# A change to a kernel

A Trainium2 kernel in raw Bass. Each change is traced through the code before it is run; then its result is given, and at the end why.

## The inputs

From the reference program:

~~~python
D_MODEL = 1024
BATCH = 1
SEQ = 256
DEPTH = 2
CHUNK = 64
N_A_LAYERS = DEPTH // 2
N_B_LAYERS = DEPTH - N_A_LAYERS
EPS = 1e-6
MA_HEADS = 8
MA_QK = 64
MA_V = D_MODEL // MA_HEADS
MA_CONV = 4
MA_QK_COLS = 2 * MA_HEADS * MA_QK
MA_PROJ = MA_QK_COLS + 2 * D_MODEL + 2 * MA_HEADS
SB_HEADS = 16
SB_DIM = D_MODEL // SB_HEADS
SB_BLOCK = 128
PEER_HEADS = 8
PEER_NKEYS = 128
PEER_EXPERTS = PEER_NKEYS * PEER_NKEYS
PEER_QDIM = 256
PEER_TOPK = 16
PEER_BLOCK = 128
PLE_DIM = 256
N_MIXERS = 2
D_FF = 2816
FFN_HALF = 0.5
MLA_HEADS = 16
MLA_Q_RANK = 512
MLA_KV_RANK = 256
MLA_NOPE = 64
MLA_ROPE = 32
MLA_V = 64
ROPE_THETA = 10000.0
FOX_HEADS = 16
FOX_HEAD_DIM = 64
Q_BLOCK = 128
N_MLA_LAYERS = (DEPTH + N_MIXERS - 1) // N_MIXERS
N_FOX_LAYERS = DEPTH // N_MIXERS
_drawn_inputs = setup_inputs
def setup_inputs(seed=0):
    out = dict(first_inputs(seed))
    for name, value in second_inputs(seed + 1).items():
        if name != "x":
            out[name + "_2"] = value
    return out
def setup_inputs(seed=0):
    import zlib
    import numpy as np
    out = dict(_drawn_inputs(seed))
    spreads = {}
    factors = {'ada_b': 3.315,
     'norm_mix_g': 6.409,
     'norm_ffn_g': 4.495,
     'ma_hnorm_g': 7.991,
     'kv_ada_b': 8.0,
     'kv_norm_g': 8.0,
     'k_norm_g': 8.0,
     'sb_q_norm_g': 8.0,
     'mla_g_q_lat_2': 3.612,
     'mla_g_qn_2': 3.76,
     'mla_g_kn_2': 3.477,
     'fox_g_qn_2': 3.949,
     'fox_g_kn_2': 3.056,
     'g_ple_2': 5.648}
    for name, (base, spread) in spreads.items():
        noise = np.random.default_rng([zlib.crc32(name.encode()), seed]).standard_normal(out[name].shape)
        drawn = base * np.exp(spread * noise) if base else spread * noise
        out[name] = __import__('jax').numpy.asarray(drawn.astype(out[name].dtype))
    for name, factor in factors.items():
        out[name] = (out[name] * factor).astype(out[name].dtype)
    return out
~~~

## The kernel

This version passes the check below. Parts that the changes do not touch are left out, as marked.

~~~python
import math
from contextlib import ExitStack
import numpy as np
import concourse.bass as bass
from concourse import mybir
F32 = mybir.dt.float32
F32R = mybir.dt.float32r
I32 = mybir.dt.int32
U32 = mybir.dt.uint32
ALU = mybir.AluOpType
ACT = mybir.ActivationFunctionType
AX = mybir.AxisListType
P = 128
S = 256
NT = S // P
D = 1024
KD = D // P
TW = 512
# ... lines 19 to 31 left out
RING = 6
UNIT = 2 * TW
PAIRS = 3
# ... lines 35 to 37 left out
def build(nc, d):
    ctx = ExitStack()
    with ctx:
        def sb(name, shape, dt=F32):
            return ctx.enter_context(nc.sbuf_tensor("sb_" + name, shape, dt))
        def sem(name):
            return ctx.enter_context(nc.semaphore(name))
        X = sb("x", [P, NT, D])
        H = sb("h", [P, NT, D])
        xt_at = nc.sbuf_base
        XT = (sb("xT_hi", [P, KD, S], F32R), sb("xT_lo", [P, KD, S], F32R))
        XTF = nc.alloc_sbuf_tensor_at("sb_xT_whole", [P, 2 * KD * S], F32, offset=xt_at)
        MOD = sb("mod", [P, 6 * D])
        GAIN = sb("gain", [P, 2, D])
        w_at = nc.sbuf_base
        W = sb("w", [P, RING, UNIT])
        WL = nc.alloc_sbuf_tensor_at("sb_w_lo", [P, RING, UNIT], F32R, offset=w_at)
        wh_at = nc.sbuf_base
# ... lines 56 to 62 stand in the diff
        before = sb("before", [P, P])
        upto = sb("upto", [P, P])
        causal = sb("causal", [P, S])
        zrow = sb("zrow", [P, TW])
        iota16 = sb("iota16", [P, 16])
        eps = sb("eps", [P, 1])
        ccol = sb("ccol", [P, KD])
        ss = sb("ss", [P, 64])
        rms = sb("rms", [P, 64])
        rs = sb("rs", [P, 64])
        unread = sb("unread", [P, 1])
        small = sb("small", [P, 256])
        bias8 = sb("bias8", [16, 2])
        bias16 = sb("bias16", [16, 1])
        posi = sb("posi", [P, NT], I32)
        rope_int = sb("rope_int", [P, NT * ROPE // 2], I32)
        r_freq_own = sb("rope_freq", [P, ROPE // 2])
        ARENA = 18432
        arena_at = nc.sbuf_base
        A = sb("arena", [P, ARENA])
        AR = nc.alloc_sbuf_tensor_at("sb_arena_r", [P, ARENA], F32R, offset=arena_at)
        PS = ctx.enter_context(nc.psum_tensor("ps", [P, 8, TW], F32))
        def part(start, *shape, of=None):
            n = int(np.prod(shape))
            assert start + n <= ARENA, (start, shape)
            v = (A if of is None else of)[:, start:start + n]
            if len(shape) == 2:
                v = v.rearrange("p (a b) -> p a b", b=shape[1])
            elif len(shape) == 3:
                v = v.rearrange("p (a b c) -> p a b c", b=shape[1], c=shape[2])
            elif len(shape) == 4:
                v = v.rearrange("p (a b c e) -> p a b c e", b=shape[1], c=shape[2], e=shape[3])
            return v
        GATE0 = XTF[:, 0:D]
        KVMOD = XTF[:, KD * S:KD * S + 2 * D]
        STAGES = []
        def stage(kind, **kw):
            kw["kind"] = kind
# ... lines 101 to 107 left out
        def turn(jobs, decay=False, fetched=0):
            stage("turn", jobs=jobs, decay=decay, fetched=fetched)
        def linear(name, kc, tiles, width, out, fetch=None):
# ... lines 111 to 118 left out
        def copy_to(dst, width=TW):
# ... lines 120 to 129 left out
                stage("topk", layer=0, weights="ada_w1", bias="ada_b1", tiles=16)
# ... lines 131 to 137 left out
        stage("ada", weights="ada_w0", bias="ada_b0", tiles=12, dst=MOD, scales=(1, 4))
# ... lines 139 to 183 left out
        linear("mla_w_in", KD, 2, 400, copy_to(a_z, 400))
# ... lines 185 to 190 left out
        stage("rope", parts=(a_q, a_k))
# ... lines 192 to 195 left out
        turn([(lambda t, k: H[:, t, k * P:(k + 1) * P], KD, P, XT)])
        linear("mla_w_o", KD, 2, TW, residual(None))
# ... lines 198 to 203 left out
        linear("fox_w_in", KD, 6, TW, copy_to(f_z))
# ... lines 205 to 210 left out
        turn([(lambda t, k: H[:, t, k * P:(k + 1) * P], KD, P, XT)])
        linear("fox_w_o", KD, 2, TW, residual(None))
# ... lines 213 to 222 left out
        w_loaded = [sem(f"w_loaded{q}") for q in range(RING)]
        unit_used = sem("unit_used")
        hi_ready = sem("hi_ready")
        lo_ready = sem("lo_ready")
        names = ["bank_ready", "bank_free0", "bank_free1", "rms_ready", "h_ready", "sq_ready", "sum_ready", "scaled_ready",
                 "turned", "turned_taken0", "turned_taken1",
                 "gates_in", "log_in", "log_out", "scan_ready", "rowsT_ready", "rows_taken", "floor_ready",
                 "decay_spread", "exponent_ready", "exp_ready", "scores_ready", "scores_taken", "probs_ready", "pv_ready",
                 "pv_taken", "soft_ready", "between_ready", "max_ready", "probsT_ready",
                 "probsT_taken0", "probsT_taken1", "conv_ready",
# ... lines 233 to 239 stand in the diff
        def counts(st):
# ... lines 241 to 247 stand in the diff
                n = (4 if isinstance(st["dst"], tuple) else 2) * st["tiles"]
                c = dict(bank_ready=3 * st["tiles"], turned_taken0=n, turned_taken1=n)
            elif k == "gates":
                c = dict(gates_in=1, log_in=1, log_out=1)
                if st["groups"] == 2:
                    c.update(scan_ready=1, rowsT_ready=1, rows_taken=1, floor_ready=1)
            elif k == "norm":
                g = NT * -(-st["width"] // (4 * P))
                c = dict(rms_ready=NT, h_ready=NT, turned=g, turned_taken0=g, turned_taken1=g)
            elif k == "turn":
                g = sum(NT * -(-j[1] // 4) for j in st["jobs"])
                n = g if isinstance(st["jobs"][0][3], tuple) else g // 2
                c = dict(turned=g, turned_taken0=n, turned_taken1=n)
            elif k == "headnorm":
                n = len(st["sides"])
                c = dict(sq_ready=NT * n, sum_ready=NT * n, rms_ready=n, scaled_ready=n - 1)
            elif k == "conv":
                c = dict(conv_ready=8)
            elif k == "mlstm":
                c = dict(decay_spread=MH, exponent_ready=MH, exp_ready=MH, scores_ready=MH, probs_ready=MH,
                         pv_ready=MH, pv_taken=MH)
# ... lines 269 to 276 stand in the diff
                         weights_ready=n // BATCH, diag_ready=n, indices_staged=NT * PH, mixed=1)
                if st["layer"] == 1:
                    c.update(top_shifted=1, top_exp=1, picked=1)
            elif k == "stick":
                n = SH // HG
                c = dict(scores_ready=n, scores_taken=n, soft_ready=n, log_in=n, between_ready=n, exponent_ready=n, exp_ready=n,
                         probs_ready=n, pv_ready=n, pv_taken=n)
            elif k == "softmax":
                n = AH // HG
                c = dict(scores_ready=n, scores_taken=n, max_ready=n, exp_ready=n, probsT_ready=3 * n, probsT_taken0=2 * n,
                         probsT_taken1=n, pv_ready=n, pv_taken=n)
            elif k == "ffn":
                c = dict(hidden_silu=FB, hidden_raw=FB, hidden_hi=FB, hidden_ready=FB, mixed=1)
            elif k == "rope":
                c = dict(angles_ready=1, sines_ready=1)
# ... lines 292 to 298 stand in the diff
        split_before = 0
        for st in STAGES:
            base.append(dict(running))
            for n_, v_ in counts(st).items():
                running[n_] += v_
            st["unit0"] = units_before
            st["units"] = {"ada": st.get("tiles", 0) * KD // 2, "topk": st.get("tiles", 0) * KD // 2, "linear": st.get("tiles", 0) * st.get("kc", 0) // 2,
                           "linearT": st.get("tiles", 0) * KD // 2, "gates": st.get("groups", 0), "subkeys": 1,
                           "ffn": 3 * FB}.get(st["kind"], 0)
            st["floats"] = {"linear": 2 * st.get("width", 0), "subkeys": 2 * PK}.get(st["kind"], UNIT)
            units_before += st["units"]
# ... lines 310 to 316 stand in the diff
                after_["split_before"] = min(AHEAD, after_["units"])
        def at(st, name, n=0):
            return base[st["n"]][name] + n
        def enter(eng, st):
            if st["n"]:
                eng.wait_ge(stage_done, 4 * st["n"])
# ... lines 323 to 325 left out
        def picking(tiles, score, cand, hot, rest):
# ... lines 327 to 336 left out
            return dict(tiles=tiles, score=score, cand=cand, hot=hot,
# ... lines 338 to 349 left out
        PICK_LATE = picking((1,), four(XTF[:, 0:2048], 16, PK), four(XTF[:, 2048:4096], PH, PTOP * PTOP),
                            WHF[:, 0:2048].rearrange("p (h a b) -> p h a b", a=PTOP, b=PTOP), WHF[:, 2048:4096])
# ... lines 352 to 406 left out
        def used(pos, turn=0):
            return RING + pos + 1 + turn * RING
        def split_hi(act, st, q, turn=0):
            if isinstance(q, int) and q < st.get("split_before", 0):
                return
            upper_part(act, st, q, turn)
        def upper_part(act, st, q, turn=0):
            pos, n = st["unit0"] + q, st["floats"]
            act.wait_ge(w_loaded[pos % RING], (turn + pos // RING + 1) * 16)
            nc.scalar.activation(WH[:, pos % RING, 0:n], W[:, pos % RING, 0:n], ACT.Copy).then_inc(hi_ready, 1)
        def split_lo(dve, st, q, turn=0):
            if isinstance(q, int) and q < st.get("split_before", 0):
                return
            lower_part(dve, nc.vector, st, q, turn)
        def lower_part(eng, e, st, q, turn=0):
            pos, n = st["unit0"] + q, st["floats"]
            eng.wait_ge(hi_ready, st["split0"] + q + 1 + turn * RING)
            e.tensor_tensor(WL[:, pos % RING, 0:n], W[:, pos % RING, 0:n],
                            WH[:, pos % RING, 0:n].bitcast(F32), ALU.subtract).then_inc(lo_ready, 1)
        block = ctx.enter_context(nc.Block())
        @block.sync
        def _(sp):
            sp.dma_start(X[:, :, :], d["x"]).then_inc(inputs_loaded, 16)
            def load(st, n, pos, turn):
                sp.wait_ge(unit_used, turn * RING + pos + 1)
                src = d[st["weights"]][n] if isinstance(n, int) else \
                    d[st["weights"]][bass.ds(n, 1)].rearrange("a p n -> (a p) n")
                sp.dma_start(W[:, pos % RING, 0:st["floats"]], src).then_inc(w_loaded[pos % RING], 16)
            for st in STAGES:
                units, pos = st["units"], st["unit0"]
                turns = units // RING if units >= 2 * RING else 0
                if turns:
                    with sp.Fori(0, turns) as i:
                        for q in range(RING):
                            load(st, i * RING + q, pos + q, i)
                for q in range(turns * RING, units):
                    load(st, q, pos + q, 0)
            sp.wait_ge(stage_done, 4 * len(STAGES))
            sp.dma_start(d["out"], X[:, :, :]).then_inc(stored, 16)
            sp.wait_ge(stored, 16)
        @block.gpsimd
        def _(pool):
            pool.memset(ident[:, :], 0.0)
# ... lines 450 to 460 stand in the diff
                               base=0, pattern=[[-1, P]], channel_multiplier=1)
            pool.affine_select(out=before[:, :], in_=ones[:, :], compare_op=ALU.is_gt, fill=0.0,
                               base=0, pattern=[[1, P]], channel_multiplier=-1)
            pool.affine_select(out=upto[:, :], in_=ones[:, :], compare_op=ALU.is_ge, fill=0.0,
                               base=0, pattern=[[1, P]], channel_multiplier=-1)
# ... lines 466 to 468 left out
            pool.drain().then_inc(SEM["outgoing_free"], PAIRS)
            def gather(st):
                u_dram, v_dram = d[f"peer_u{st['layer']}"], d[f"peer_v{st['layer']}"]
                n0 = st["gather0"] * NT * PSLOTS
                def claim(name, count):
                    pool.wait_ge(SEM[name], count)
                    pool.sem_inc(SEM["claimed"], 1)
                def fetch(t, i, e):
                    m = n0 + t * PSLOTS + i * PTOP
                    pool.tensor_copy(STAGED[:, e, :], EXPERT[:, t, bass.ds(i * PTOP, PTOP)]
                                     ).then_inc(SEM["indices_staged"], 1)
                    claim("indices_staged", at(st, "indices_staged", t * PH + 1) + i)
                    for ab in range(2):
                        for ring, table, free, loaded in ((UROWS, u_dram, "expert_free", u_loaded),
                                                          (VROWS, v_dram, "mix_free", v_loaded)):
                            for q in range(BATCH):
                                claim(free, m + ab * BATCH + q + 1)
                                pool.indirect_dma_start(
                                    ring[:, q, :], None, table,
                                    bass.IndirectOffsetOnAxis(ap=STAGED[:, e, ab * BATCH + q:ab * BATCH + q + 1],
                                                              axis=0)).then_inc(loaded[q], 16)
                for t in range(NT):
                    if t == 1 and st["layer"] == 1:
                        pool.wait_ge(SEM["picked"], at(st, "picked", 1))
                    with pool.Fori(0, PH // 2) as i:
                        for e in range(2):
                            fetch(t, i * 2 + e, e)
            def headnorm(st):
# ... lines 497 to 499 left out
                for t in range(NT):
                    x = heads_of(st["sides"][0][0], t, heads * hd).rearrange("p (h e) -> p h e", e=hd)
                    pool.tensor_tensor(x, x, GAIN[:, k % 2, 0:hd].unsqueeze(1).to_broadcast([P, heads, hd]), ALU.mult)
            def topk(st):
                def take(j, lap, dst):
                    pool.wait_ge(SEM["bank_free0"], at(st, "bank_free0", j + 1) + lap)
                    pool.tensor_tensor(dst, dst, OUTGOING[:, j % PAIRS, :], ALU.add
                                       ).then_inc(SEM["outgoing_free"], 1)
                own = 6 * D // TW
                pool.wait_ge(bias_loaded, 16 * 4)
                with pool.Fori(0, own // PAIRS) as i:
                    for j in range(PAIRS):
                        take(j, i * PAIRS, MOD[:, bass.ds(i * (PAIRS * TW) + j * TW, TW)])
                for j in range(own, st["tiles"]):
                    take(j, 0, KVMOD[:, (j - own) * TW:(j - own + 1) * TW])
            for st in STAGES:
                enter(pool, st)
                if st["kind"] == "gather":
                    gather(st)
                elif st["kind"] == "topk" and "tiles" in st:
                    topk(st)
                elif st["kind"] == "headnorm" and len(st["sides"]) == 2:
                    headnorm(st)
                elif st.get("decay") and st["kind"] == "turn":
                    pool.memset(f_qT[FOX_D:FOX_D + 1, :, :], 1.0)
                elif st.get("next"):
                    for q in range(st["next"]["split_before"]):
                        lower_part(pool, nc.gpsimd, st["next"], q)
                leave(pool)
        def ffn_schedule(eng, unit, hidden):
# ... lines 530 to 532 left out
            with eng.Fori(0, (FB - 2) // 2) as i:
# ... lines 534 to 538 left out
            hidden(FB - 1, 0)
        @block.tensor
        def _(pe):
            mm, tr = nc.tensor.matmul, nc.tensor.transpose
            pe.wait_ge(consts_ready, 1)
            pe.drain().then_inc(unit_used, RING)
# ... lines 545 to 552 stand in the diff
                return WH[:, pos % RING, :], WL[:, pos % RING, :]
            def moving(st, q, turn, lhs, kc, width, halves, free):
                per = kc // 2
                for u in range(per):
                    w = [x[:, 0:2 * width].rearrange("p (k n) -> p k n", n=width)
                         for x in unit_of(st, q * per + u, turn)]
                    for t in range(halves):
                        if u == 0 and free is not None:
                            pe.wait_ge(SEM[f"bank_free{t}"], at(st, f"bank_free{t}", q - PAIRS + 1) + free)
                        for k in range(2):
                            for n, (a, b) in enumerate(PASSES):
                                ins = mm(PS[:, 2 * (q % PAIRS) + t, 0:width], lhs(a, 2 * u + k, t), w[b][:, k, :],
                                         start=u + k + n == 0, stop=u == per - 1 and k == 1 and n == 2)
                        if t == halves - 1:
                            ins.then_inc(unit_used, 1)
                        elif u == per - 1:
                            ins.then_inc(SEM["bank_ready"], 1)
            def linear(st):
# ... lines 571 to 612 stand in the diff
                        w = [x.rearrange("p (k n) -> p k n", n=TW) for x in unit_of(st, j * KD // 2 + u)]
                        for b in range(4):
                            n = 4 * j + b
                            if u == 0 and n >= 8:
                                if isinstance(st["dst"], tuple):
                                    pe.wait_ge(SEM["turned_taken1"], at(st, "turned_taken1", n - 7))
# ... lines 619 to 621 left out
                            for k in range(2):
                                for m, (a, c) in enumerate(PASSES):
                                    ins = mm(PS[:, n % 8, 0:S], w[c][:, k, b * P:(b + 1) * P], XT[a][:, 2 * u + k, :],
                                             start=u + k + m == 0, stop=u == KD // 2 - 1 and k == 1 and m == 2)
                            if b == 3:
                                ins.then_inc(unit_used, 1)
                            elif u == KD // 2 - 1:
                                ins.then_inc(SEM["bank_ready"], 1)
            def gates(st):
                groups = st["groups"]
                for g in range(groups):
                    w = [x.rearrange("p (k n) -> p k n", n=P) for x in unit_of(st, g)]
                    for k in range(KD):
                        for n, (a, c) in enumerate(PASSES):
                            ins = mm(PS[:, g, 0:S], w[c][:, k, :], XT[a][:, k, :], start=k + n == 0,
                                     stop=k == KD - 1 and n == 2)
                    ins.then_inc(unit_used, 1)
# ... lines 639 to 644 left out
            def transposes(st, jobs):
                n = 0
                for src, chunks, width, _ in jobs:
                    for t in range(NT):
                        if st["kind"] == "norm":
# ... lines 650 to 694 left out
            def subkeys(st):
                keep_warm(8)
                w = [x[:, 0:2 * PK].rearrange("p (k n) -> p k n", n=PK) for x in unit_of(st, 0)]
                for t in range(NT):
                    for b in range(16):
# ... lines 700 to 702 left out
                        if b % 4 == 3:
                            ins.then_inc(unit_used if t * 4 + b // 4 == 7 else SEM["bank_ready"], 1)
            def gather(st):
# ... lines 706 to 708 left out
                for t in range(NT):
                    with pe.Fori(0, PH) as i:
                        for ab in range(2):
                            for q in range(BATCH):
                                n = t * PSLOTS + ab * BATCH + q
                                pe.wait_ge(v_loaded[q], 16 * ((m0 + n) // BATCH + 1) + 32 * i)
                                pe.wait_ge(SEM["diag_ready"], at(st, "diag_ready", n + 1) + PTOP * i)
# ... lines 716 to 721 left out
                ins.then_inc(SEM["mixed"], 1)
# ... lines 723 to 804 left out
            def ffn(st):
                for b in range(4):
                    mm(PS[:, 4 + b, :], zrow[:, 0:P], zrow[:, :], start=True, stop=False, skip_group_check=True)
                def gate_up(q, f, turn, lap):
                    for a in range(2):
# ... lines 810 to 814 left out
                        ins.then_inc(unit_used, 1)
                def down(q, f, turn, lap):
                    pe.wait_ge(SEM["hidden_ready"], at(st, "hidden_ready", f + 1) + lap)
# ... lines 818 to 824 left out
                    ins.then_inc(unit_used, 1)
# ... lines 826 to 835 left out
                ins.then_inc(SEM["mixed"], 1)
            parts = dict(ada=ada, topk=topk, norm=norm, headnorm=headnorm, linear=linear, linearT=linearT,
# ... lines 838 to 845 left out
        def _(act):
# ... lines 847 to 850 left out
            act.dma_start(ccol[:, :], d["c"]).then_inc(bias_loaded, 16)
# ... lines 852 to 858 left out
            f(ccol[:, :], ccol[:, :], ACT.Silu).then_inc(SEM["sines_ready"], 1)
            act.drain().then_inc(SEM["diag_ready"], 1)
            def load_table(func):
                f(unread[:, :], eps[:, :], func)
            def linear(st):
# ... lines 864 to 868 left out
                for j in range(st["tiles"]):
                    for q in range((j + 1) * per, min((j + 2) * per, st["units"])):
                        split_hi(act, st, q)
                    for t in range(NT):
                        what, dst, *_ = st["out"](t, j)
                        if what in ("sigmoid", "copy by ACT") or (what == "copy" and t == 0):
                            if t == 0:
                                act.wait_ge(SEM["bank_ready"], at(st, "bank_ready", j + 1))
                            else:
                                act.wait_ge(unit_used, used(st["unit0"] + (j + 1) * per - 1))
# ... lines 879 to 883 left out
            def linearT(st):
# ... lines 885 to 887 left out
                for j in range(st["tiles"]):
                    for q in range(4 * j + 4, min(4 * j + 8, st["units"])):
                        split_hi(act, st, q)
                    for b in range(0, 4, 1 if parts_ else 2):
                        n = 4 * j + b
                        if b == 3:
                            act.wait_ge(unit_used, used(st["unit0"] + 4 * j + 3))
# ... lines 895 to 904 left out
            def gates(st):
# ... lines 906 to 908 left out
                act.wait_ge(unit_used, used(st["unit0"] + st["groups"] - 1))
# ... lines 910 to 921 left out
            def taken(st, jobs):
                n = 0
                for _, chunks, width, dst in jobs:
                    for t in range(NT):
                        for c0 in range(0, chunks, 4):
                            if n % 2 == 0 or isinstance(dst, tuple):
                                c1 = min(c0 + 4, chunks)
                                act.wait_ge(SEM["turned"], at(st, "turned", n + 1))
                                f((dst[0] if isinstance(dst, tuple) else dst)[0:width, c0:c1, t * P:(t + 1) * P],
                                  PS[0:width, n % 8, 0:(c1 - c0) * P].rearrange("p (a b) -> p a b", b=P),
                                  ACT.Copy).then_inc(SEM["turned_taken0"], 1)
                            n += 1
            def split_ahead(st):
                if st["next"]:
                    for q in range(st["next"]["split_before"]):
# ... lines 937 to 980 left out
                    f(m_w[:, h % 2, :], m_w[:, h % 2, :], ACT.Exp).then_inc(SEM["exp_ready"], 1)
            def subkeys(st):
                split_hi(act, st, 0)
                for t in range(NT):
                    for b in range(0, 4, 2):
# ... lines 986 to 991 stand in the diff
                    act.drain()
                    act.dma_start(MOD[:, :], d[st["bias"]].partition_broadcast(P)).then_inc(bias_loaded, 16)
                    act.dma_start(KVMOD, d["kv_ada_b"].partition_broadcast(P)).then_inc(bias_loaded, 16)
# ... lines 995 to 1018 stand in the diff
                    with act.Fori(first, end) as i:
                        for ab in range(2):
                            n = t * PSLOTS + ab * BATCH
                            act.wait_ge(SEM["dots_ready"], at(st, "dots_ready", n // BATCH + 1) + 2 * i)
                            f(GELU[:, ab, :], DOTS[:, ab, :], ACT.Gelu).then_inc(SEM["gelu_ready"], 1)
                            act.wait_ge(SEM["weights_ready"], at(st, "weights_ready", n // BATCH + 1) + 2 * i)
                            for q in range(BATCH):
                                act.wait_ge(SEM["mix_free"], at(st, "mix_free", n + q + 1) + PTOP * i)
                                f(DIAG[:, q, :], ident[:, :], ACT.Copy, scale=WEIGHTS[:, ab, q:q + 1]
                                  ).then_inc(SEM["diag_ready"], 1)
                if st["layer"] == 1:
                    mix(0, 0, LATE[2])
                    act.wait_ge(SEM["top_shifted"], at(st, "top_shifted", 1))
                    f(PICK_LATE["best"], PICK_LATE["best"], ACT.Exp).then_inc(SEM["top_exp"], 1)
# ... lines 1033 to 1054 left out
            def softmax(st):
                probs, probT = soft_bufs(st)
                load_table(ACT.Exp)
                for g in range(AH // HG):
# ... lines 1059 to 1067 left out
                    for n in (0, 2):
                        act.wait_ge(SEM["probsT_ready"], at(st, "probsT_ready", 3 * g + n + 1))
                        f(probT[:, n * TW:(n + 1) * TW], PS[:, 3 + n, :], ACT.Copy).then_inc(SEM["probsT_taken0"], 1)
            def ffn(st):
                def hidden(fb, i):
                    b = fb % 2
                    act.wait_ge(unit_used, used(st["unit0"] + (1 if fb == 0 else 3 * fb), i))
                    f(f_gate[:, b, :], PS[:, b, 0:S], ACT.Silu).then_inc(SEM["hidden_silu"], 1)
                    act.wait_ge(SEM["hidden_raw"], at(st, "hidden_raw", fb + 1) + 2 * i)
                    f(f_hidden[0][:, b, :], f_raw[:, b, :], ACT.Copy).then_inc(SEM["hidden_hi"], 1)
                ffn_schedule(act, lambda q, i: split_hi(act, st, q, i), hidden)
            def rope(st):
                act.wait_ge(SEM["angles_ready"], at(st, "angles_ready", 1))
                f(r_cs, r_ang, ACT.Sin).then_inc(SEM["sines_ready"], 1)
# ... lines 1082 to 1095 stand in the diff
            for st in STAGES:
                enter(act, st)
                past = STAGES[st["n"] - 1] if st["n"] else {}
                if len(past.get("sides", ())) == 2 and past["gain"] + 2 < len(gains):
                    load_gain(past["gain"] + 2)
                if st["kind"] in parts:
                    parts[st["kind"]](st)
                if st["kind"] in ("gather", "ffn", "stick", "softmax", "mlstm") or \
                        st["kind"] == "linear" and st["weights"].startswith("ple_gate"):
                    act.drain()
                    load_table(ACT.Sqrt)
                leave(act)
        @block.vector
        def _(dve):
            v = nc.vector
            tt, ts, stt, cp = v.tensor_tensor, v.tensor_scalar, v.scalar_tensor_tensor, v.tensor_copy
# ... lines 1112 to 1148 stand in the diff
            def linear(st):
                per = st["kc"] // 2
                for q in range(per):
                    split_lo(dve, st, q)
                for j in range(st["tiles"]):
                    for q in range((j + 1) * per, min((j + 2) * per, st["units"])):
                        split_lo(dve, st, q)
                    for t in range(NT):
                        what, dst, *gate = st["out"](t, j)
                        if what == "residual" or (what == "copy" and t == 1):
                            if t == 0:
                                dve.wait_ge(SEM["bank_ready"], at(st, "bank_ready", j + 1))
                            else:
                                dve.wait_ge(unit_used, used(st["unit0"] + (j + 1) * per - 1))
                            src = PS[:, 2 * (j % PAIRS) + t, 0:st["width"]]
                            if what == "copy":
                                if len(dst.shape) == 3:
                                    src = src.rearrange("p (a b) -> p a b", b=dst.shape[2])
                                cp(dst, src).then_inc(SEM[f"bank_free{t}"], 1)
                            elif gate[0] is None:
                                tt(dst, dst, src, ALU.add).then_inc(SEM[f"bank_free{t}"], 1)
                            else:
                                tmp = H[:, t, j * TW:(j + 1) * TW]
                                tt(tmp, gate[0], src, ALU.mult).then_inc(SEM[f"bank_free{t}"], 1)
                                dve.drain()
                                tt(dst, dst, tmp, ALU.add)
            def linearT(st):
                parts_ = isinstance(st["dst"], tuple)
                for q in range(4):
                    split_lo(dve, st, q)
                for j in range(st["tiles"]):
                    for q in range(4 * j + 4, min(4 * j + 8, st["units"])):
                        split_lo(dve, st, q)
                    for b in range(4) if parts_ else (1, 3):
                        n = 4 * j + b
                        if parts_:
                            dve.wait_ge(SEM["turned_taken0"], at(st, "turned_taken0", n + 1))
                            tt(st["dst"][1][:, n, :], PS[:, n % 8, 0:S], st["dst"][0][:, n, :].bitcast(F32),
                               ALU.subtract).then_inc(SEM["turned_taken1"], 1)
                            continue
                        if b == 3:
                            dve.wait_ge(unit_used, used(st["unit0"] + 4 * j + 3))
                        else:
                            dve.wait_ge(SEM["bank_ready"], at(st, "bank_ready", 3 * j + b + 1))
                        cp(st["dst"][:, n, :], PS[:, n % 8, 0:S]).then_inc(SEM["turned_taken1"], 1)
            def log_sigmoid_cumsum(st, m, pre, e, t_, out):
                dve.wait_ge(SEM["gates_in"], at(st, "gates_in", 1))
                dve.wait_ge(SEM["log_out"], at(st, "log_out", 1))
                stt(t_[0:m, :], pre[0:m, :], 0.0, e[0:m, :], ALU.min, ALU.subtract)
# ... lines 1198 to 1201 left out
            def gates(st):
                for g in range(st["groups"]):
                    split_lo(dve, st, g)
                if st["groups"] == 2:
# ... lines 1206 to 1214 left out
                    cp(m_rT, PS[:, 2, 0:NT * MH].rearrange("p (a b) -> p a b", b=MH)).then_inc(SEM["rows_taken"], 1)
# ... lines 1216 to 1218 left out
            def taken(st, jobs):
                n = 0
                for _, chunks, width, dst in jobs:
                    for t in range(NT):
                        for c0 in range(0, chunks, 4):
                            c1 = min(c0 + 4, chunks)
                            if isinstance(dst, tuple):
                                dve.wait_ge(SEM["turned_taken0"], at(st, "turned_taken0", n + 1))
                                hi, lo = (x[0:width, c0:c1, t * P:(t + 1) * P] for x in dst)
                                tt(lo, PS[0:width, n % 8, 0:(c1 - c0) * P].rearrange("p (a b) -> p a b", b=P),
                                   hi.bitcast(F32), ALU.subtract).then_inc(SEM["turned_taken1"], 1)
# ... lines 1230 to 1311 left out
            def mlstm(st):
                def exponent(h):
# ... lines 1314 to 1321 left out
                    ts(m_w[:, b, :], m_w[:, b, :], 0.0, None, ALU.min).then_inc(SEM["exponent_ready"], 1)
                def take(h):
                    b = h % 2
                    dve.wait_ge(SEM["pv_ready"], at(st, "pv_ready", h + 1))
                    num = PS[:, 4 + b, :].rearrange("p (t n) -> p t n", t=2)
                    den = m_den.rearrange("p (a b) -> p a b", a=4)
                    cp(den[:, 0, 0:2].unsqueeze(2), num[:, :, MV:MV + 1])
                    dve.drain()
                    stt(den[:, 1, 0:2], den[:, 0, 0:2], -1.0, den[:, 0, 0:2], ALU.mult, ALU.max)
                    dve.drain()
                    tt(den[:, 2, 0:2].unsqueeze(2), den[:, 1, 0:2].unsqueeze(2), m_floor[:, :, h:h + 1], ALU.max)
                    dve.drain()
                    v.reciprocal(den[:, 3, 0:2], den[:, 2, 0:2])
                    dve.drain()
                    for t in range(NT):
                        ts(m_h[:, t, h * MV:(h + 1) * MV], num[:, t, 0:MV], den[:, 3, t:t + 1], None, ALU.mult)
                    dve.drain().then_inc(SEM["pv_taken"], 1)
# ... lines 1339 to 1355 left out
            def subkeys(st):
                split_lo(dve, st, 0)
                for t in range(NT):
                    for b in range(1, 4, 2):
                        n = t * 4 + b
                        if n == 7:
                            dve.wait_ge(unit_used, used(st["unit0"]))
# ... lines 1363 to 1383 left out
                every = [(t, h, p) for t in range(len(b["tiles"])) for h in range(PH) for p in range(2)]
# ... lines 1385 to 1389 left out
                for t in range(len(b["tiles"])):
# ... lines 1391 to 1394 left out
                both = [(t, h) for t in range(len(b["tiles"])) for h in range(PH)]
                best16([b["cand"][:, t, h, :] for t, h in both], [b["best"][:, t, h, :] for t, h in both],
                       [b["best_at"][:, t, h * PTOP:(h + 1) * PTOP] for t, h in both])
            def chosen(st, b):
                tiles = b["tiles"]
# ... lines 1400 to 1404 left out
                tt(b["best"], b["best"], sums, ALU.subtract).then_inc(SEM["top_shifted"], 1)
# ... lines 1406 to 1421 left out
                dve.wait_ge(SEM["top_exp"], at(st, "top_exp", 1))
# ... lines 1423 to 1427 left out
            def topk(st):
                b = PICK_BOTH if st["layer"] == 0 else PICK_FIRST
                best_halves(b)
                best_pairs(b)
                chosen(st, b)
            def gather(st):
                m0 = st["gather0"] * NT * PSLOTS
                def weigh(t, first, end):
                    with dve.Fori(first, end) as i:
                        for ab in range(2):
# ... lines 1438 to 1446 left out
                            dve.wait_ge(SEM["diag_ready"], at(st, "diag_ready", t * PSLOTS) + PTOP * i)
                            tt(WEIGHTS[:, ab, :], GELU[:, ab, :], GATE[:, t, bass.ds(i * PTOP + ab * BATCH, BATCH)],
                               ALU.mult).then_inc(SEM["weights_ready"], 1)
# ... lines 1450 to 1461 left out
                dve.wait_ge(SEM["mixed"], at(st, "mixed", 1))
# ... lines 1463 to 1468 left out
            def stick(st):
# ... lines 1470 to 1475 left out
                def take(g):
                    dve.wait_ge(SEM["pv_ready"], at(st, "pv_ready", g + 1))
                    cp(H[:, :, g * 256:(g + 1) * 256], PS[:, 6, :].rearrange("p (t n) -> p t n", t=2)
                       ).then_inc(SEM["pv_taken"], 1)
# ... lines 1480 to 1488 left out
                for g in range(SH // HG):
# ... lines 1490 to 1493 left out
                    ts(x, x, 0.0, None, ALU.min).then_inc(SEM["exponent_ready"], 1)
# ... lines 1495 to 1502 left out
            def softmax(st):
# ... lines 1504 to 1519 left out
                for g in range(AH // HG):
# ... lines 1521 to 1524 left out
                    cp(probT[:, TW:2 * TW], PS[:, 4, :]).then_inc(SEM["probsT_taken1"], 1)
# ... lines 1526 to 1540 left out
            def rope(st):
# ... lines 1542 to 1569 left out
                ts(r_ang, r_ang, 3.1415925, -3.1415925, ALU.min, ALU.max).then_inc(SEM["angles_ready"], 1)
                dve.wait_ge(SEM["sines_ready"], at(st, "sines_ready", 1))
# ... lines 1572 to 1584 left out
            def ffn(st):
# ... lines 1586 to 1594 left out
                dve.wait_ge(SEM["mixed"], at(st, "mixed", 1))
# ... lines 1596 to 1598 left out
            parts = dict(ada=ada, norm=norm, linear=linear, linearT=linearT, gates=gates, conv=conv, mlstm=mlstm,
# ... lines 1600 to 1692 left out
~~~

## The check

Each version is built for the chip and then run in the instruction-level simulator with its race detector on. The run must end, and the outputs must be finite and agree with the reference within bounds. A version can fail by a data race, a semaphore race, a deadlock, NaN or inf, wrong values, a read of memory that it has not written, or a refusal by the build. The simulator fills memory that was never written with NaN and refuses most reads of bytes that still belong to an earlier tile.

## Change 1, to the kernel above

~~~diff
--- before.py
+++ after.py
@@ -56,7 +56,9 @@
         WH = sb("w_hi", [P, RING, UNIT], F32R)
         WHF = nc.alloc_sbuf_tensor_at("sb_w_hi_whole", [P, RING * UNIT], F32, offset=wh_at)
         OUTGOING = WHF[:, 0:PAIRS * TW].rearrange("p (a b) -> p a b", b=TW)
-        CB = (sb("cb_hi", [P, KD, P], F32R), sb("cb_lo", [P, KD, P], F32R))
+        PARTIAL = WHF[:, PAIRS * TW:(PAIRS + 2) * TW].rearrange("p (a b) -> p a b", b=TW)
+        warm = sb("warm", [P, TW], F32R)
+        groups_sum = sb("groups_sum", [P, P])
         ident = sb("ident", [P, P])
         ones = sb("ones", [P, P])
         after = sb("after", [P, P])
@@ -233,7 +235,7 @@
                  "hidden_silu", "hidden_raw", "hidden_hi", "hidden_ready",
                  "angles_ready", "sines_ready", "top_shifted", "top_exp", "picked",
                  "expert_free", "mix_free", "dots_ready", "gelu_ready", "weights_ready", "diag_ready",
-                 "claimed", "outgoing_free", "indices_staged", "mixed"]
+                 "parts_ready", "whole_ready", "claimed", "outgoing_free", "indices_staged", "mixed"]
         SEM = {n: sem(n) for n in names}
         u_loaded = [sem(f"u_loaded{q}") for q in range(BATCH)]
         v_loaded = [sem(f"v_loaded{q}") for q in range(BATCH)]
@@ -241,7 +243,7 @@
             k = st["kind"]
             c = {}
             if k == "ada":
-                c = dict(bank_free0=st["tiles"])
+                c = dict(bank_free0=st["tiles"], parts_ready=st["tiles"], whole_ready=st["tiles"])
             elif k == "linear":
                 c = dict(bank_ready=st["tiles"], bank_free0=st["tiles"], bank_free1=st["tiles"])
             elif k == "linearT":
@@ -269,8 +271,8 @@
             elif k == "subkeys":
                 c = dict(bank_ready=7)
             elif k == "topk":
-                c = dict(top_shifted=1, top_exp=1, bank_free0=st.get("tiles", 0),
-                         outgoing_free=st.get("tiles", 0))
+                c = dict(top_shifted=1, top_exp=1, bank_free0=st.get("tiles", 0), parts_ready=st.get("tiles", 0),
+                         whole_ready=st.get("tiles", 0), outgoing_free=st.get("tiles", 0))
             elif k == "gather":
                 n = NT * PSLOTS
                 c = dict(expert_free=n, mix_free=n, dots_ready=n // BATCH, gelu_ready=n // BATCH,
@@ -292,7 +294,7 @@
             return c
         base = []
         running = {n: 0 for n in names}
-        running.update(sines_ready=1, angles_ready=1, diag_ready=1, outgoing_free=PAIRS)
+        running.update(sines_ready=1, diag_ready=1, outgoing_free=PAIRS)
         units_before = 0
         gathers_before = 0
         norms_before = 0
@@ -310,7 +312,7 @@
             st["gather0"] = gathers_before
             gathers_before += st["kind"] == "gather"
             st["split0"] = split_before
-            split_before += 0 if st["kind"] == "topk" else st["units"]
+            split_before += 0 if st["kind"] in ("topk", "ada") else st["units"]
         for st, after_ in zip(STAGES, STAGES[1:] + [{}]):
             st["next"] = after_ if st["kind"] in ("norm", "turn") and after_.get("units") else None
             if st["next"]:
@@ -450,11 +452,15 @@
             pool.memset(ones[:, :], 1.0)
             pool.memset(causal[:, :], 0.0)
             pool.memset(zrow[:, :], 0.0)
+            pool.memset(warm[:, :], 1.0)
+            pool.memset(groups_sum[:, :], 0.0)
             pool.memset(eps[:, :], EPS)
             pool.memset(m_v[:, :, :, MV:MV + 1], 1.0)
             pool.iota(iota16[:, :], pattern=[[1, 16]], base=0, channel_multiplier=0,
                       allow_small_or_imprecise_dtypes=True)
             pool.drain()
+            for g in range(4):
+                pool.memset(groups_sum[32 * g:32 * g + 1, :], 1.0)
             pool.affine_select(out=ident[:, :], in_=ident[:, :], compare_op=ALU.not_equal, fill=1.0,
                                base=0, pattern=[[-1, P]], channel_multiplier=1)
             pool.affine_select(out=after[:, :], in_=ones[:, :], compare_op=ALU.is_gt, fill=0.0,
@@ -545,8 +551,7 @@
             PASSES = ((0, 0), (0, 1), (1, 0))
             def keep_warm(products, bank=7):
                 for _ in range(products):
-                    mm(PS[:, bank, :], CB[0][:, 0, :], CB[0][:, 0:4, :].rearrange("p a b -> p (a b)"),
-                       start=True, stop=True)
+                    mm(PS[:, bank, :], warm[:, 0:P], warm[:, :], start=True, stop=True)
             def unit_of(st, q, turn=0):
                 pos = st["unit0"] + q
                 pe.wait_ge(lo_ready, st["split0"] + q + 1 + turn * RING)
@@ -571,42 +576,35 @@
                 for j in range(st["tiles"]):
                     moving(st, j, 0, lambda a, k, t: XT[a][:, k, t * P:(t + 1) * P], st["kc"], st["width"], NT,
                            0 if j >= PAIRS else None)
-            def ada(st):
-                if st["n"] == 0:
-                    pe.wait_ge(SEM["angles_ready"], 1)
-                tiles = st["tiles"]
-                def one(j, turn, free):
-                    moving(st, j, turn, lambda a, k, t: CB[a][:, k, :], KD, TW, 1, free)
-                looped = tiles // PAIRS if tiles >= 2 * PAIRS else 0
-                if looped:
-                    for j in range(PAIRS):
-                        one(j, 0, None)
-                    with pe.Fori(1, looped) as i:
-                        for j in range(PAIRS):
-                            one(j, i * 2, i * PAIRS)
-                for j in range(looped * PAIRS, tiles):
-                    one(j, 0, 0 if j >= PAIRS else None)
-            def topk(st):
-                def one(j, turn, free):
+            def vector_times(st, tiles):
+                def parts(j):
                     for u in range(KD // 2):
                         pos = st["unit0"] + 4 * j + u
-                        pe.wait_ge(w_loaded[pos % RING], (turn + pos // RING + 1) * 16)
+                        pe.wait_ge(w_loaded[pos % RING], (pos // RING + 1) * 16)
                         w = W[:, pos % RING, :].rearrange("p (k n) -> p k n", n=TW)
-                        if u == 0 and free is not None:
-                            pe.wait_ge(SEM["bank_free0"], at(st, "bank_free0", j - PAIRS + 1) + free)
                         for k in range(2):
-                            ins = mm(PS[:, 2 * (j % PAIRS), :], ccol[:, 2 * u + k:2 * u + k + 1].to_broadcast([P, P]),
-                                     w[:, k, :], start=u + k == 0, stop=u == KD // 2 - 1 and k == 1)
+                            kk = 2 * u + k
+                            g = kk % 4
+                            ins = mm(PS[32 * g:32 * g + 32, 2 * (j % PAIRS), :],
+                                     ccol[:, kk:kk + 1].to_broadcast([P, 32]), w[:, k, :], start=kk < 4, stop=kk >= 4)
                         ins.then_inc(unit_used, 1)
-                tiles = st.get("tiles", 0)
-                if tiles:
-                    for j in range(PAIRS):
-                        one(j, 0, None)
-                    with pe.Fori(1, tiles // PAIRS) as i:
-                        for j in range(PAIRS):
-                            one(j, i * 2, i * PAIRS)
-                    for j in range(tiles // PAIRS * PAIRS, tiles):
-                        one(j, 0, 0)
+                def whole(j):
+                    if j >= PAIRS:
+                        pe.wait_ge(SEM["bank_free0"], at(st, "bank_free0", j - PAIRS + 1))
+                    pe.wait_ge(SEM["parts_ready"], at(st, "parts_ready", j + 1))
+                    mm(PS[:, 2 * (j % PAIRS) + 1, :], groups_sum[:, :], PARTIAL[:, j % 2, :], start=True, stop=True
+                       ).then_inc(SEM["whole_ready"], 1)
+                parts(0)
+                for j in range(1, tiles):
+                    parts(j)
+                    whole(j - 1)
+                whole(tiles - 1)
+            def ada(st):
+                pe.wait_ge(SEM["sines_ready"], 1)
+                vector_times(st, st["tiles"])
+            def topk(st):
+                if "tiles" in st:
+                    vector_times(st, st["tiles"])
             def linearT(st):
                 for j in range(st["tiles"]):
                     for u in range(KD // 2):
@@ -986,6 +984,11 @@
                         n = t * 4 + b
                         act.wait_ge(SEM["bank_ready"], at(st, "bank_ready", n + 1))
                         f(score_of(st, t)[:, 4 * b:4 * b + 4, :], PS[:, n, :].rearrange("p (a b) -> p a b", b=P), ACT.Copy)
+            def part_of(st, j):
+                act.wait_ge(unit_used, used(st["unit0"] + 4 * j + 3))
+                if j >= 2:
+                    act.wait_ge(SEM["whole_ready"], at(st, "whole_ready", j - 1))
+                f(PARTIAL[:, j % 2, :], PS[:, 2 * (j % PAIRS), :], ACT.Copy).then_inc(SEM["parts_ready"], 1)
             def topk(st):
                 if "tiles" in st:
                     f(GATE0, mod(5), ACT.Copy)
@@ -995,24 +998,26 @@
                 def one_plus(x, tiles):
                     act.wait_ge(SEM["outgoing_free"], at(st, "outgoing_free", tiles))
                     f(x, x, ACT.Copy, bias=1.0)
-                def take(j, turn, lap):
-                    act.wait_ge(unit_used, used(st["unit0"] + 4 * j + 3, turn))
-                    act.wait_ge(SEM["outgoing_free"], at(st, "outgoing_free", j + 1 - PAIRS) + lap)
-                    f(OUTGOING[:, j % PAIRS, :], PS[:, 2 * (j % PAIRS), :], ACT.Copy).then_inc(SEM["bank_free0"], 1)
-                def take_laps(first, end):
-                    with act.Fori(first, end) as i:
-                        for j in range(PAIRS):
-                            take(j, i * 2, i * PAIRS)
+                def take(j):
+                    act.wait_ge(SEM["whole_ready"], at(st, "whole_ready", j + 1))
+                    act.wait_ge(SEM["outgoing_free"], at(st, "outgoing_free", j + 1 - PAIRS))
+                    f(OUTGOING[:, j % PAIRS, :], PS[:, 2 * (j % PAIRS) + 1, :], ACT.Copy
+                      ).then_inc(SEM["bank_free0"], 1)
+                def columns_(first, end):
+                    for j in range(first, end):
+                        part_of(st, j)
+                        if j > first:
+                            take(j - 1)
+                    take(end - 1)
                 if "tiles" in st:
-                    take_laps(0, 3)
+                    columns_(0, 9)
                     one_plus(mod(1), 4)
                 act.wait_ge(SEM["top_shifted"], at(st, "top_shifted", 1))
                 best = (PICK_BOTH if st["layer"] == 0 else PICK_FIRST)["best"]
                 f(best, best, ACT.Exp).then_inc(SEM["top_exp"], 1)
                 if "tiles" in st:
-                    take_laps(3, st["tiles"] // PAIRS)
+                    columns_(9, st["tiles"])
                     one_plus(mod(4), 10)
-                    take(st["tiles"] - 1, 0, 0)
                     one_plus(KVMOD[:, D:2 * D], 16)
             def gather(st):
                 def mix(t, first, end):
@@ -1082,14 +1087,8 @@
             def ada(st):
                 act.dma_start(st["dst"][:, 0:st["tiles"] * TW], d[st["bias"]].partition_broadcast(P)
                               ).then_inc(bias_loaded, 16)
-                units = st["units"]
-                looped = units // (2 * RING) if units >= 4 * RING else 0
-                if looped:
-                    with act.Fori(0, looped) as i:
-                        for q in range(2 * RING):
-                            split_hi(act, st, q, i * 2)
-                for q in range(looped * 2 * RING, units):
-                    split_hi(act, st, q)
+                for j in range(st["tiles"]):
+                    part_of(st, j)
             parts = dict(ada=ada, norm=norm, linear=linear, linearT=linearT, gates=gates, conv=conv, mlstm=mlstm,
                          headnorm=headnorm, turn=turn, subkeys=subkeys, topk=topk,
                          gather=gather, stick=stick, softmax=softmax, ffn=ffn, rope=rope)
@@ -1112,37 +1111,13 @@
             dve.drain().then_inc(SEM["expert_free"], BATCH)
             dve.drain().then_inc(SEM["mix_free"], BATCH)
             dve.wait_ge(consts_ready, 1)
-            dve.wait_ge(SEM["sines_ready"], 1)
-            spread = part(0, KD, P)
-            for k in range(KD):
-                ts(spread[:, k, :], ones[:, :], ccol[:, k:k + 1], None, ALU.mult)
-            dve.drain()
-            cp(CB[0][:, :, :], spread)
-            dve.drain()
-            tt(CB[1][:, :, :], spread, CB[0][:, :, :].bitcast(F32), ALU.subtract)
-            dve.drain().then_inc(SEM["angles_ready"], 1)
             def ada(st):
                 tiles, dst = st["tiles"], st["dst"]
                 dve.wait_ge(bias_loaded, 16 * 2)
-                def split(j, turn):
-                    for q in range(4):
-                        split_lo(dve, st, 4 * j + q, turn)
-                def take(j, turn, lap):
-                    dve.wait_ge(unit_used, used(st["unit0"] + 4 * j + 3, turn))
-                    o = dst[:, j * TW:(j + 1) * TW] if isinstance(lap, int) else \
-                        dst[:, bass.ds(lap * (PAIRS * TW) + j * TW, TW)]
-                    tt(o, o, PS[:, 2 * (j % PAIRS), :], ALU.add).then_inc(SEM["bank_free0"], 1)
-                split(0, 0)
-                looped = tiles // PAIRS - 1 if tiles >= 2 * PAIRS else 0
-                if looped:
-                    with dve.Fori(0, looped) as i:
-                        for j in range(PAIRS):
-                            split(j + 1, i * 2)
-                            take(j, i * 2, i)
-                for j in range(looped * PAIRS, tiles):
-                    if j + 1 < tiles:
-                        split(j + 1, 0)
-                    take(j, 0, 0)
+                for j in range(tiles):
+                    o = dst[:, j * TW:(j + 1) * TW]
+                    dve.wait_ge(SEM["whole_ready"], at(st, "whole_ready", j + 1))
+                    tt(o, o, PS[:, 2 * (j % PAIRS) + 1, :], ALU.add).then_inc(SEM["bank_free0"], 1)
                 dve.drain()
                 for s in st["scales"]:
                     ts(dst[:, s * D:(s + 1) * D], dst[:, s * D:(s + 1) * D], 1.0, None, ALU.add)
~~~

### Trace

1. The hunks in order:
   - CB (two [128,8,128]) goes. PARTIAL is a view of WHF floats 1536:2560. `warm` F32R and `groups_sum` F32 are added.
   - Semaphores `parts_ready` and `whole_ready` are added.
   - `counts` gains both names for ada and topk.
   - `angles_ready=1` leaves the running start.
   - `split0` no longer advances over ada.
   - Pool fills `warm` and `groups_sum`.
   - `keep_warm` reads `warm`.
   - PE ada and topk become `vector_times`.
   - ACT gains `part_of`, and topk is unrolled over `columns_`.
   - ACT ada drops its splits.
   - DVE drops the CB preamble and the ada splits, and reads odd banks.

2. Space and views. CB frees 8192 B per partition; `warm` takes 2048 and `groups_sum` 512, so usage falls. OUTGOING is WHF 0:1536 and PARTIAL ends at 2560, disjoint and inside 6144.

3. Who writes the new constants? Pool memsets `warm` to 1.0 and `groups_sum` to 0. `pool.drain()` stands before the four row memsets at partitions 0, 32, 64, 96, so zero and one are ordered. Each row start is a quadrant start. PE begins with `pe.wait_ge(consts_ready, 1)`; the increment is in left-out lines and its placement cannot be read. `warm` as lhsT is [128,128] and as rhs [128,512], one bank of output, both F32R. Legal operands.

4. Does ccol hold silu(c) before PE reads it? `f(ccol..., ACT.Silu).then_inc(SEM["sines_ready"], 1)` and PE ada waits for 1. The increment rides on the activation itself. The start value `sines_ready=1` is kept, so rope waits for 2. The removed DVE increment of `angles_ready` matches the removed start value; rope now waits for 1. Both counters agree.

5. The products of `parts(j)`. kk runs 0..7 and g = kk%4. kk=0..3 start on partitions 0:32, 32:64, 64:96, 96:128, and kk=4..7 accumulate and stop. Does kk=1's start clear kk=0's bits in the same bank? The Trainium skill's PSUM page gives the zero region as the bank times the quadrants written, so each start touches only its own quadrant. Each quadrant gets two products: g=0 holds chunks 0 and 4, g=3 holds 3 and 7. Different column tiles may share a bank, as the same page says. lhsT is [128,32] with zero step, rhs [128,512], both fp32. All 128 rows are written, so no unwritten row enters PARTIAL. There is a group check (`skip_group_check` exists); its granularity is not printed.

6. The sum. `groups_sum` as lhsT has ones in rows 0, 32, 64, 96 for all 128 columns. Every output partition gets the sum of those rows, which is all eight chunks. Rows inside a group are equal, so taking one is right. The operands are fp32, so no split is needed.

7. PE order in ada, 12 tiles. The sequence is parts(0), parts(1), whole(0), parts(2), whole(1), parts(3). parts(3) reuses bank 0: has ACT read tile 0? whole(0) already waited `parts_ready` 1. For parts(11), whole(9) waited 10 and bank 4's earlier tile 8 needed 9. whole(3) writes bank 1 and waits `bank_free0` 1, tile 0's release; whole(11) waits 9, tile 8's. PARTIAL[j%2]: part_of(2) waits `whole_ready` 1, part_of(11) waits 10. Every reuse is covered.

8. Bank collisions. While PE writes bank 2 for tile 1, ACT may read bank 0. whole(0) writes bank 1, which DVE reads only after `whole_ready` 1. Even banks have PE and ACT, odd banks PE and the taker. Each handoff is on a completion semaphore.

9. Ring W. For pos 0 PE waits `w_loaded[0]` 16; for pos 6, 32; for pos 47 in slot 5, 128. Every unit increments `unit_used`, and SP waits pos+1 with RING already credited, so pos 6 loads after unit 0 is used. part_of(0) waits 6+3+1=10, which is unit 3 complete. Matmuls complete in order by the TensorE page, so the last increment covers all four groups.

10. Split counters. Ada no longer increments `hi_ready` or `lo_ready`, and `split0` skips its units; the next splitting stage starts at 0 on both sides. Could a norm or turn precede ada and split its units ahead? PE ada formerly tested `st["n"] == 0`, and only one ada call is printed. It needs nothing from before. WH slots 1 and 2, overlaid by PARTIAL, are next written after the stage gate `4 * st["n"]`; the body of `leave` is left out.

11. topk with 16 tiles. ACT: part_of(0), part_of(1), take(0), up to part_of(8), take(7), take(8). take(8) needs whole(8), which PE issues after parts(9); parts(9) needs only W from SP. No cycle. ACT then waits `top_shifted`; DVE's printed topk waits on no PE result. Then part_of(9) needs `whole_ready` 8, already met. PE whole(9) waits `parts_ready` 10. Last: part_of(15), take(14), take(15). At j=11 whole waits `bank_free0` 9, take(8), already done. No deadlock.

12. OUTGOING. take(3) waits `outgoing_free` base+1, Pool's tile 0. Pool tile j waits `bank_free0` j+1: laps of 3 up to 11, then 12..15, with ACT incrementing in tile order. one_plus(mod(1),4) covers tiles 2,3; mod(4) tiles 8,9 with 10; KVMOD's second half tiles 14,15 with 16. The constants match.

13. Does DVE scratch in topk overlap WHF 1536:2560? PICK_LATE uses WHF 0:4096, but in the gather stage, after the gate. PICK_BOTH and PICK_FIRST lie in left-out lines. Undecided.

14. DVE ada. `bias_loaded` 32 stands before the adds, then `tt(o, o, PS[odd])` increments `bank_free0`, then a drain before the scale step. The removed `sines_ready` wait guarded only reads of ccol, which DVE no longer makes. The arena scratch went with it.

15. Weighing. No printed line gives a fault. The riskiest new access is the four interleaved groups in one bank, closed by the per-quadrant zero region and `start=kk < 4`; next is PARTIAL's place in WHF during topk, whose neighbours are not printed. The forecast is a pass.

Verdict before the run: it passes the check (chance of passing: 80 in 100).

### Result

The version was refused by the build.

~~~text
AssertionError: memset: ap has dtype dt.float32r, which MEMSET cannot write (the compiler back end fails NEFF generation with NCC_IXCG864, an ISA check); memset a float32 bitcast of the access pattern instead, ap.bitcast(dt.float32), which fills it with the constant's float32 bits (a float32r matmul truncates the low 12 mantissa bits of whatever the tile holds)
  line 1664, in kernel: build(nc, d)
  line 449, in build: @block.gpsimd
  line 455, in _: pool.memset(warm[:, :], 1.0)
~~~

## Trying a fix

The message names a memset whose access pattern has dtype float32r, which MEMSET cannot write. Its line 455 is `pool.memset(warm[:, :], 1.0)`, reached from the gpsimd block at line 449. The change declares `warm = sb("warm", [P, TW], F32R)` and added this fill. Step 3 of the trace followed its value and order but not the dtype the instruction writes. The repair has to write the same bytes through a float32 view and leave `warm` F32R for the products of `keep_warm`. The bitcast belongs on the memset: a float32 declaration would change the operands' dtype on the tensor engine. The value 1.0 has zero low mantissa bits, so truncation alters nothing. The change's other fills, of `groups_sum`, are on an F32 tensor, as `sb` defaults to F32, and need no bitcast.

~~~diff
--- before.py
+++ after.py
@@ -453,5 +453,5 @@
             pool.memset(causal[:, :], 0.0)
             pool.memset(zrow[:, :], 0.0)
-            pool.memset(warm[:, :], 1.0)
+            pool.memset(warm[:, :].bitcast(F32), 1.0)
             pool.memset(groups_sum[:, :], 0.0)
             pool.memset(eps[:, :], EPS)
~~~

The memset now sees float32 and writes the same 2048 bytes per partition, so the refusal ends; no count or space changes. The build stopped before the tensor block, so later faults may have been hidden: the group check on four interleaved 32-partition products in one bank, and the place of `PARTIAL` in `WHF` beside left-out views during topk. Both look sound from the printed lines, so a pass is likelier than not. Chance of passing: 77 in 100.

The patched version failed with a data race.

~~~text
RaceCondition: Serialization hazard (Pool instruction with Q7 core 0 writing SBUF partitions 32-47 then Pool instruction with Q7 core 2 writing SBUF partitions 32-47): the earlier instruction is Pool instruction #16 and engine Pool is only synchronized with Pool instructions through #14 when the current instruction issues; two Q7 cores both reading, or both writing, the same 16 SBUF partitions at the same time can corrupt data and hang the Pool engine (seen on trn2 hardware). Make the Pool engine wait for the earlier instruction's completion before it issues the current one.
Earlier instruction:
I-1022 :  PL Memset out=[dt.float32@sb_groups_sum_set+4096:[[128, 1], [1, 128]]] mode=Const constant=1065353216 
Current instruction:
[cut]
~~~

### A second try, on top of the first

The first patch held: the float32r refusal is gone and a fault it hid shows. The message's earlier instruction is Pool #16, a Memset of `groups_sum` at element 4096 = 32 * 128, so row 32, g=1 of the change's new loop; 1065353216 is the bit pattern of 1.0. Q7 cores count from the operand's start partition, so core 0 writes there. The current instruction is cut; it is likely `pool.affine_select(out=ident[:, :], ...)`, the next full-height write, where core 2 serves partitions 32-47. The `pool.drain()` before the loop covers only through #14, and none follows the loop. The four row memsets all start on core 0 in different blocks and do not clash. Rows 64 and 96 meet the same selects with cores 4 and 6. One drain after the loop orders all of them.

~~~diff
--- before.py
+++ after.py
@@ -462,4 +462,5 @@
             for g in range(4):
                 pool.memset(groups_sum[32 * g:32 * g + 1, :], 1.0)
+            pool.drain()
             pool.affine_select(out=ident[:, :], in_=ident[:, :], compare_op=ALU.not_equal, fill=1.0,
                                base=0, pattern=[[-1, P]], channel_multiplier=1)
~~~

The new drain waits for all four row memsets before any `affine_select` issues, so no two cores meet on one block of 16 partitions. It adds no semaphore count and no space, and Pool waits there on nothing but itself. What remains is whatever this early stop hid: the four groups sharing a bank, and `PARTIAL` against the left-out users of `WHF` in topk. Neither shows a printed fault, so a pass is likelier. Chance of passing: 78 in 100.

The patched version passed the check.

The first patch's run had already shown the refusal gone, and this run shows the race gone with the drain. The message's current instruction is cut, so that it is a full-height select after the loop is read from the code order. The patched version was not run on a chip. The patch cures both faults. The drain gives up the overlap of the row fills with the selects. The second try's "none follows the loop" is false: `pool.drain().then_inc(SEM["outgoing_free"], PAIRS)` follows, but only after the selects, too late for them. No other printed place needs mending.

## Why change 1 failed

The deciding rule for the refusal comes from its message: the instruction that fills a tensor must be able to write the dtype of the access pattern it writes through, whatever its reader wants. Before the change no printed memset had an F32R output: `ones`, `causal`, `zrow` and `eps` take `sb`'s default F32, and `CB[0]` was filled by `cp(CB[0][:, :, :], spread)` on the Vector engine.

The race has its own rule. The Trainium skill's GPSIMD page says that consecutive Pool instructions are no barrier between Q7 cores. Cores are counted from the operand's start partition, so a row fill that starts at 32, 64 or 96 uses another core than a full-height instruction does there. Before the change the printed constant fills and selects at the head of the Pool block started at partition 0, which left each core on its own 16 partitions there.

On a chip. The build refuses this version, so no program exists and nothing reaches a chip.

The trace in hindsight. Step 3 missed two things. It checked `warm` as a matmul operand and closed with "Legal operands.", without asking whether the writer may output F32R. It then used `pool.drain()` to order zero before one, noted that "Each row start is a quadrant start", and did not look at what follows the row memsets. Step 15's "No printed line gives a fault" is false: the memset of `warm` and the selects right after the row memsets are both printed.

The printed code gave both warnings. `warm` is declared F32R while the constants filled beside it are F32, and the removed path built its F32R data with a copy and a subtract. The row memsets are followed at once by full-height selects, with a drain on one side of the loop only.

The counts hold on recount: 8192 B freed against 2048 + 512, PARTIAL ending at float 2560, `w_loaded` 128 for pos 47, 10 units for the first `part_of`, and `bank_free0` 9 at j=11. The failing build stopped before any of the semaphore or bank reasoning was exercised. The patched version ran through it and passed, which agrees with steps 5 to 12 and with step 13's open question about `WHF` being harmless in the simulator.

To carry over. When a change adds a constant tensor in F32R for matmul use, check the dtype that its filling instruction writes as well as the dtype that the matmul reads; a memset needs a float32 view of it. When Pool compute instructions start at different partitions, work out which Q7 cores serve the same 16 partitions.
